# A change to a kernel

A Trainium2 kernel in Tile. Each change is traced through the code before it is run; then its result is given, and at the end why.

## The inputs

From the reference program:

~~~python
D_MODEL = 1024
BATCH = 1
SEQ = 256
DEPTH = 2
N_MIXERS = 2
N_HEADS = 16
HEAD_DIM = D_MODEL // N_HEADS
MOBA_BLOCK = 256
MOBA_TOPK = 3
Q_CHUNK = 32
ROPE_THETA = 10000.0
CONV_WIDTH = 3
D_FF = 2816
RMS_EPS = 1e-6
NEG_INF = -1e30
N_CONV_LAYERS = (DEPTH + 1) // 2
N_ATTN_LAYERS = DEPTH // 2
kernel_name = "hybrid_shortconv_moba_convffn"
_drawn_inputs = setup_inputs
def setup_inputs(seed: int = 0) -> dict:
    key = jax.random.key(seed)
    ks = jax.random.split(key, 16)
    D = D_MODEL
    f32 = jnp.float32
    def nrm(k, shape, scale):
        return jax.random.normal(k, shape, dtype=f32) * scale
    return {
        "x": nrm(ks[0], (BATCH, SEQ, D), 1.0),
        "mix_norm": 1.0 + nrm(ks[1], (DEPTH, D), 0.02),
        "sc_w_in": nrm(ks[2], (N_CONV_LAYERS, D, 3 * D), D ** -0.5),
        "sc_w_conv": nrm(ks[3], (N_CONV_LAYERS, CONV_WIDTH, D), CONV_WIDTH ** -0.5),
        "sc_w_out": nrm(ks[4], (N_CONV_LAYERS, D, D), D ** -0.5),
        "moba_w_qkv": nrm(ks[5], (N_ATTN_LAYERS, D, 3 * D), D ** -0.5),
        "moba_w_o": nrm(ks[6], (N_ATTN_LAYERS, D, D), D ** -0.5),
        "ffn_norm": 1.0 + nrm(ks[7], (DEPTH, D), 0.02),
        "ffn_w_up": nrm(ks[8], (DEPTH, D, 2 * D_FF), D ** -0.5),
        "ffn_w_conv": nrm(ks[9], (DEPTH, CONV_WIDTH, 2 * D_FF), CONV_WIDTH ** -0.5),
        "ffn_w_down": nrm(ks[10], (DEPTH, D_FF, D), D_FF ** -0.5),
        "final_norm": 1.0 + nrm(ks[11], (D,), 0.02),
    }
def setup_inputs(seed=0):
    import zlib
    import numpy as np
    out = dict(_drawn_inputs(seed))
    spreads = {}
    factors = {'ffn_norm': 3.469, 'final_norm': 2.827}
    for name, (base, spread) in spreads.items():
        noise = np.random.default_rng([zlib.crc32(name.encode()), seed]).standard_normal(out[name].shape)
        drawn = base * np.exp(spread * noise) if base else spread * noise
        out[name] = __import__('jax').numpy.asarray(drawn.astype(out[name].dtype))
    for name, factor in factors.items():
        out[name] = (out[name] * factor).astype(out[name].dtype)
    return out
~~~

## The kernel

This version passes the check below.

~~~python
from contextlib import ExitStack
import numpy as np
import concourse.bass as bass
import concourse.tile as tile
from concourse import mybir
from concourse._compat import with_exitstack
F32 = mybir.dt.float32
F32R = mybir.dt.float32r
AF = mybir.ActivationFunctionType
ALU = mybir.AluOpType
P = 128
D = 1024
T = 256
DFF = 2816
NH = 16
HD = 64
ND = D // P
NF = DFF // P
EPS = 1e-6
NEG = -1e30
U = 1024
U0 = 3 * 2 * P
LAG_MIX = 2
LAG_FFN = 4
NG = 5
LOADS = 5
SPLITS = 5
AHEAD = 3
NBIG = 10
NT = 10
NPS = 7
def weight_plan():
    plan = [("first", q) for q in range(4)]
    for j in range(ND):
        if j:
            plan += [("in", 0, 1, j), ("in", 0, 2, j), ("in", 0, 0, j)]
        if j >= LAG_MIX:
            plan.append(("out", 0, j - LAG_MIX))
    plan += [("out", 0, j) for j in range(ND - LAG_MIX, ND)]
    for layer in range(2):
        if layer == 1:
            plan += [("v", h, c) for h in range(2) for c in range(4)]
            for p in range(ND):
                plan += [("q", p), ("k", p)]
            plan += [("o", p) for p in range(ND)]
        for j in range(NF):
            plan += [("up", layer, 0, j), ("up", layer, 1, j)]
            if j >= LAG_FFN:
                plan.append(("down", layer, j - LAG_FFN))
        plan += [("down", layer, j) for j in range(NF - LAG_FFN, NF)]
    return plan
PLAN = weight_plan()
INDEX = {k: i for i, k in enumerate(PLAN)}
NU = len(PLAN)
WIDTH = [U0 if k[0] == "first" else U for k in PLAN]
CHUNKS = [[0], [1], [2], [3], [4]]
while CHUNKS[-1][-1] + 1 < NU:
    _s = CHUNKS[-1][-1] + 1
    CHUNKS.append(list(range(_s, min(_s + 2, NU))))
CHUNK_OF = {u: (c, sum(WIDTH[v] for v in us if v < u)) for c, us in enumerate(CHUNKS) for u in us}
CHUNK_WIDTH = [sum(WIDTH[u] for u in us) for us in CHUNKS]
CHUNK_START = [P * sum(CHUNK_WIDTH[:c]) for c in range(len(CHUNKS))]
class InOrder:
    def __init__(self, tc, engine):
        self.tc, self.engine, self.last = tc, engine, None
    def __getattr__(self, name):
        f = getattr(self.engine, name)
        def call(*args, **kw):
            r = f(*args, **kw)
            if self.last is not None:
                self.tc.add_manual_dep(
                    r.ins,
                    self.last.name,
                    mybir.DependencyInfo(
                        mybir.DependencyClass.NoSync, mybir.DependencyReason.DATA
                    ),
                    reason="issue order",
                )
            self.last = r.ins
            return r
        return call
@with_exitstack
def trunk(ctx: ExitStack, tc: tile.TileContext, x, wall, gains, small, ropes, masks, out):
    nc = tc.nc
    V, S, G, E = (InOrder(tc, e) for e in (nc.vector, nc.scalar, nc.gpsimd, nc.tensor))
    cp = ctx.enter_context(tc.tile_pool(name="cp", bufs=1))
    wp = ctx.enter_context(tc.tile_pool(name="wp", bufs=LOADS))
    ap_ = ctx.enter_context(tc.tile_pool(name="act", bufs=2))
    pp = ctx.enter_context(tc.tile_pool(name="pp", bufs=4, space=bass.MemoryType.PSUM))
    xt = [cp.tile([P, 2, T], F32, name=f"xt{i}") for i in range(4)]
    gn_c = cp.tile([P, NG * ND], F32, name="gn_c")
    sm = cp.tile([P, 3 * ND + 2 * 3 * 2 * NF], F32, name="sm")
    rope_c = cp.tile([P, 4, T], F32, name="rope_c")
    mk = cp.tile([P, P + T + 2], F32, name="mk")
    ones = cp.tile([P, P], F32, name="ones")
    def gain(i, m):
        return gn_c[:, i * ND + m : i * ND + m + 1]
    def mix_tap(t, j):
        o = t * ND + j
        return sm[:, o : o + 1]
    def ffn_tap(layer, t, half, j):
        o = 3 * ND + ((layer * 3 + t) * 2 + half) * NF + j
        return sm[:, o : o + 1]
    state = {"dma": 0, "split": 0}
    raw, hi, lo = {}, {}, {}
    def load_chunk():
        c = state["dma"]
        state["dma"] += 1
        w = CHUNK_WIDTH[c]
        raw[c] = wp.tile([P, w], F32, name=f"raw{c}", tag="raw", bufs=LOADS)
        s = CHUNK_START[c]
        nc.sync.dma_start(raw[c], wall[s : s + P * w].rearrange("(p f) -> p f", p=P))
    def split_next():
        u = state["split"]
        if u >= NU:
            return
        state["split"] += 1
        c, o = CHUNK_OF[u]
        while state["dma"] <= min(c + LOADS - 1, len(CHUNKS) - 1):
            load_chunk()
        w = WIDTH[u]
        src = raw[c][:, o : o + w]
        hi[u] = wp.tile([P, w], F32R, name=f"hi{u}", tag="hi", bufs=SPLITS)
        lo[u] = wp.tile([P, w], F32R, name=f"lo{u}", tag="lo", bufs=SPLITS)
        S.activation(hi[u], src, AF.Copy)
        V.tensor_sub(lo[u], src, hi[u].bitcast(F32))
    def unit(key):
        u = INDEX[key]
        while state["split"] <= u:
            split_next()
        return hi[u], lo[u]
    tasks = []
    def spawn(*gens):
        tasks.extend(gens)
    def slot(splits=1):
        for _ in range(splits):
            split_next()
        for g in list(tasks):
            if next(g, StopIteration) is StopIteration:
                tasks.remove(g)
    def bank(name, tag="b"):
        return pp.tile([P, 2, T], F32, name=name, tag=tag, bufs=4)
    class Norm:
        def __init__(self):
            self.xh, self.xl, self.acc = [None] * ND, [None] * ND, None
    def xslice(m):
        return xt[m // 2][:, m % 2, :]
    def square(i, pair, nm):
        sq = ap_.tile([P, 2, T], F32, name=f"sq{i}_{pair}", tag="big", bufs=NBIG)
        S.activation(sq, xt[pair], AF.Square)
        if pair == 0:
            nm.acc = sq
        else:
            acc = ap_.tile([P, 2, T], F32, name=f"acc{i}_{pair}", tag="big", bufs=NBIG)
            G.tensor_add(acc, nm.acc, sq)
            nm.acc = acc
    def scaled(i, pair, nm):
        for m in (2 * pair, 2 * pair + 1):
            xh = ap_.tile([P, T], F32R, name=f"xh{i}_{m}", tag=f"xh{m}", bufs=1)
            xl = ap_.tile([P, T], F32R, name=f"xl{i}_{m}", tag=f"xl{m}", bufs=1)
            S.activation(xh, xslice(m), AF.Copy, scale=gain(i, m))
            V.scalar_tensor_tensor(
                xl, xslice(m), gain(i, m), xh.bitcast(F32), op0=ALU.mult, op1=ALU.subtract
            )
            nm.xh[m], nm.xl[m] = xh, xl
    def prep(i, pair, nm):
        scaled(i, pair, nm)
        square(i, pair, nm)
    def sqrt_table():
        t = ap_.tile([P, 1], F32, name="warm", tag="warm", bufs=1)
        S.activation(t, ones[:, 0:1], AF.Sqrt)
    def finish_norm(i, nm, squared=False, cols=False):
        ps = bank(f"ss{i}")
        for h in range(2):
            E.matmul(ps[:, 0, :], ones, nm.acc[:, h, :], start=h == 0, stop=h == 1)
        if cols:
            for t in range(2):
                for h in range(2):
                    E.matmul(
                        ps[:, 1, t : t + 1],
                        nm.acc[:, h, t * P : (t + 1) * P],
                        ones[:, 0:1],
                        start=False,
                        stop=h == 1,
                        skip_group_check=True,
                    )
        n = T + 2 if cols else T
        rms = ap_.tile([P, T + 2], F32, name=f"rms{i}", tag="rms", bufs=1)
        ss = ps.rearrange("p a t -> p (a t)")[:, :n]
        mean = ap_.tile([P, T + 2], F32, name=f"mean{i}", tag="mean", bufs=1)
        V.tensor_scalar(mean[:, :n], ss, 1.0 / D, EPS, op0=ALU.mult, op1=ALU.add)
        S.activation(rms[:, :n], mean[:, :n], AF.Sqrt)
        nm.r = ap_.tile([P, T + 2], F32, name=f"rstd{i}", tag="rstd", bufs=2)
        V.reciprocal(nm.r[:, :n], rms[:, :n])
        if squared:
            nm.r2 = ap_.tile([P, T], F32, name=f"rstd2{i}", tag="rstd2", bufs=1)
            V.tensor_mul(nm.r2, nm.r[:, :T], nm.r[:, :T])
    def passes(dst, w, a, start, stop):
        wh, wl = w
        ah, al = a
        kw = {"skip_group_check": True}
        E.matmul(dst, wh, ah, start=start, stop=False, **kw)
        E.matmul(dst, wh, al, start=False, stop=False, **kw)
        E.matmul(dst, wl, ah, start=False, stop=stop, **kw)
    def project(dst, w, nm, ks=range(ND), start=True):
        wh, wl = w
        for k in ks:
            s = slice(k * P, (k + 1) * P)
            passes(
                dst, (wh[:, s], wl[:, s]), (nm.xh[k], nm.xl[k]), start=start and k == 0, stop=k == ND - 1
            )
    class Accum:
        def __init__(self, name):
            self.b = [bank(f"{name}{i}", tag="a") for i in range(4)]
        def add(self, key, a, first, last, ms=range(ND)):
            wh, wl = unit(key)
            for m in ms:
                s = slice(m * P, (m + 1) * P)
                passes(
                    self.b[m // 2][:, m % 2, :],
                    (wh[:, s], wl[:, s]),
                    a,
                    start=first and m % 2 == 0,
                    stop=last,
                )
        def finish(self, keys, parts, then):
            for pair in range(4):
                for m in (2 * pair, 2 * pair + 1):
                    for n, (key, a) in enumerate(zip(keys, parts)):
                        self.add(key, a, False, n == len(keys) - 1, [m])
                V.tensor_add(xt[pair], xt[pair], self.b[pair])
                then(pair)
                if pair % 2:
                    slot()
    def split_act(h, l, v):
        S.activation(h, v, AF.Copy)
        V.tensor_sub(l, v, h.bitcast(F32))
    def half_tile(name):
        return ap_.tile([P, T], F32, name=name, tag="t", bufs=NT)
    def pair_tile(name):
        return ap_.tile([P, 2, T], F32, name=name, tag="big", bufs=NBIG)
    def split_tiles(name):
        return tuple(
            ap_.tile([P, T], F32R, name=name + c, tag="ps" + c, bufs=NPS) for c in "hl"
        )
    def taps(y, src, w):
        S.activation(y, src, AF.Copy, scale=w(2))
        V.scalar_tensor_tensor(y[:, 1:], src[:, : T - 1], w(1), y[:, 1:], op0=ALU.mult, op1=ALU.add)
        V.scalar_tensor_tensor(y[:, 2:], src[:, : T - 2], w(0), y[:, 2:], op0=ALU.mult, op1=ALU.add)
    nc.scalar.dma_start(gn_c, gains)
    for i in range(4):
        nc.scalar.dma_start(xt[i], x[:, 2 * i : 2 * i + 2, :])
        load_chunk()
    nc.gpsimd.dma_start(sm, small)
    nc.gpsimd.dma_start(rope_c, ropes)
    nc.gpsimd.dma_start(mk, masks)
    ident = mk[:, 0:P]
    causal1 = mk[:, P : P + T]
    causal0 = causal1[:, P:T]
    hmask = [mk[:, P + T + h : P + T + h + 1] for h in range(2)]
    V.memset(ones, 1.0)
    sqrt_table()
    nm = Norm()
    acc, ys = Accum("mo"), {}
    def mix_cv(j, cv_ps, out_y):
        cn, cv, y = (half_tile(f"{n}{j}") for n in ("cn", "cv", "y"))
        V.tensor_mul(cn, cv_ps[:, 0, :], nm0.r2)
        yield
        V.tensor_mul(cv, cv_ps[:, 1, :], cn)
        yield
        taps(y, cv, lambda t: mix_tap(t, j))
        G.tensor_mul(y, y, nm0.r[:, :T])
        out_y.append(y)
    def mix_b(j, b_ps, in_y):
        yield
        yb = half_tile(f"yb{j}")
        V.tensor_mul(yb, b_ps[:, 0, :], in_y[0])
        yield
        ys[j] = split_tiles(f"ys{j}")
        split_act(*ys[j], yb)
    nm0 = nm
    cv_ps, b_ps = bank("cv0"), bank("b0")
    dsts = (cv_ps[:, 0, :], cv_ps[:, 1, :], b_ps[:, 0, :])
    for q in range(4):
        scaled(0, q, nm)
        wh, wl = unit(("first", q))
        for k2 in range(2):
            for i, dst in enumerate(dsts):
                s = slice((2 * i + k2) * P, (2 * i + k2 + 1) * P)
                k = 2 * q + k2
                passes(
                    dst, (wh[:, s], wl[:, s]), (nm.xh[k], nm.xl[k]), start=k == 0 and i != 1, stop=k == 7
                )
    for q in range(4):
        split_next()
        square(0, q, nm)
    finish_norm(0, nm, squared=True)
    box = []
    spawn(mix_cv(0, cv_ps, box))
    slot()
    spawn(mix_b(0, b_ps, box))
    for j in range(1, ND):
        cv_ps, b_ps, box = bank(f"cv{j}"), bank(f"b{j}"), []
        project(cv_ps[:, 0, :], unit(("in", 0, 1, j)), nm)
        spawn(mix_cv(j, cv_ps, box))
        slot()
        project(cv_ps[:, 1, :], unit(("in", 0, 2, j)), nm, start=False)
        slot()
        project(b_ps[:, 0, :], unit(("in", 0, 0, j)), nm)
        spawn(mix_b(j, b_ps, box))
        slot()
        if j >= LAG_MIX:
            acc.add(("out", 0, j - LAG_MIX), ys[j - LAG_MIX], j == LAG_MIX, False)
            slot()
    while tasks:
        slot(0)
    nm = Norm()
    acc.finish(
        [("out", 0, j) for j in (ND - 2, ND - 1)],
        [ys[j] for j in (ND - 2, ND - 1)],
        lambda pair: prep(1, pair, nm),
    )
    def ffn(layer, nm, i, then):
        acc, ps = Accum(f"fo{layer}"), {}
        gus = {}
        def half(j, h, gn, y):
            V.tensor_mul(gn[:, h, :], gus[j][:, h, :], nm.r[:, :T])
            yield
            taps(y[:, h, :], gn[:, h, :], lambda t: ffn_tap(layer, t, h, j))
        def whole(j):
            gn, y = pair_tile(f"gn{layer}_{j}"), pair_tile(f"gy{layer}_{j}")
            s, p = half_tile(f"s{layer}_{j}"), half_tile(f"p{layer}_{j}")
            a = half(j, 0, gn, y)
            next(a)
            yield
            next(a, None)
            b = half(j, 1, gn, y)
            next(b)
            yield
            S.activation(s, y[:, 0, :], AF.Silu)
            next(b, None)
            yield
            V.tensor_mul(p, s, y[:, 1, :])
            yield
            ps[j] = split_tiles(f"ps{layer}_{j}")
            split_act(*ps[j], p)
        for j in range(NF):
            gu = gus[j] = bank(f"gu{layer}_{j}")
            wg, wu = unit(("up", layer, 0, j)), unit(("up", layer, 1, j))
            if j == 0:
                for ks in ((0, 1), (2, 3), (4, 5), (6, 7)):
                    project(gu[:, 0, :], wg, nm, ks)
                    project(gu[:, 1, :], wu, nm, ks, start=False)
                slot()
                finish_norm(i, nm)
                spawn(whole(j))
                slot()
            else:
                project(gu[:, 0, :], wg, nm)
                spawn(whole(j))
                slot()
                project(gu[:, 1, :], wu, nm, start=False)
                slot()
            if j >= LAG_FFN:
                acc.add(("down", layer, j - LAG_FFN), ps[j - LAG_FFN], j == LAG_FFN, False)
                slot()
        for j in range(NF - LAG_FFN, NF - 2):
            acc.add(("down", layer, j), ps[j], False, False)
            slot()
        while tasks:
            slot(0)
        sqrt_table()
        acc.finish(
            [("down", layer, j) for j in (NF - 2, NF - 1)],
            [ps[j] for j in (NF - 2, NF - 1)],
            then,
        )
    nm2 = Norm()
    ffn(0, nm, 1, lambda pair: prep(2, pair, nm2))
    nm = nm2
    vz = [cp.tile([P, NH, P], F32, name=f"vz{t}") for t in range(2)]
    rope = cp.tile([P, 4, T], F32, name="rope")
    for t in range(2):
        G.memset(vz[t], 0.0)
    def evac_v(half, vps):
        for t in range(2):
            src = vps[t].rearrange("p a t -> p (a t)").rearrange("p (h d) -> p h d", d=HD)
            for e in range(2):
                S.activation(
                    vz[t][:, half * 8 + e : half * 8 + 8 : 2, e * HD : (e + 1) * HD],
                    src[:, e::2, :],
                    AF.Copy,
                    scale=nm.r[:, T + t : T + t + 1],
                )
            yield
    def scale_rope():
        for i in range(4):
            G.tensor_mul(rope[:, i, :], rope_c[:, i, :], nm.r[:, :T])
            yield
    for half in range(2):
        vps = [bank(f"v{half}_{t}") for t in range(2)]
        for c in range(4):
            wh, wl = unit(("v", half, c))
            for k2 in range(2):
                k = 2 * c + k2
                s = slice(k2 * 512, (k2 + 1) * 512)
                for t in range(2):
                    ts_ = slice(t * P, (t + 1) * P)
                    dst = vps[t].rearrange("p a t -> p (a t)")
                    kw = {"skip_group_check": True}
                    E.matmul(dst, nm.xh[k][:, ts_], wh[:, s], start=k == 0, stop=False, **kw)
                    E.matmul(dst, nm.xl[k][:, ts_], wh[:, s], start=False, stop=False, **kw)
                    E.matmul(dst, nm.xh[k][:, ts_], wl[:, s], start=False, stop=k == 7, **kw)
            if half == 0 and c == 3:
                finish_norm(2, nm, cols=True)
                spawn(scale_rope())
            if c == 3:
                spawn(evac_v(half, vps))
            slot()
    def rotate(dst, ps, ci, tag):
        rot, t1 = half_tile(f"rot{tag}"), half_tile(f"t1{tag}")
        S.activation(rot[0:64, :], ps[64:128, :], AF.Copy)
        S.activation(rot[64:128, :], ps[0:64, :], AF.Copy)
        V.tensor_mul(t1, ps, rope[:, ci, :])
        G.tensor_mul(rot, rot, rope[:, ci + 1, :])
        yield
        V.tensor_add(dst, t1, rot)
    os_, qs, kzs, prs = {}, {}, {}, {}
    def q_task(p, ps):
        qs[p] = half_tile(f"q{p}")
        yield from rotate(qs[p], ps[:, 0, :], 0, f"q{p}")
    def k_task(p, ps):
        k = half_tile(f"k{p}")
        yield from rotate(k, ps[:, 1, :], 2, f"k{p}")
        kz = kzs[p] = pair_tile(f"kz{p}")
        for h in range(2):
            S.activation(kz[:, h, :], k, AF.Copy, scale=hmask[h])
    def scores(p):
        q, kz = qs.pop(p), kzs.pop(p)
        s0 = bank(f"s0_{p}", tag="a" if p < ND - 1 else "b")
        s1 = bank(f"s1_{p}", tag="a" if p < ND - 1 else "b")
        E.matmul(s0[:, :, :P], q[:, 0:P], kz[:, :, :P], start=True, stop=True)
        E.matmul(s1, q[:, P:T], kz, start=True, stop=True)
        spawn(softmax(p, s0, s1))
    def softmax(p, s0, s1):
        sm0, sm1 = pair_tile(f"sm0_{p}"), pair_tile(f"sm1_{p}")
        mx, nmx, sums, inv = (
            ap_.tile([P, 4], F32, name=f"{n}{p}", tag=n) for n in ("mx", "nmx", "sums", "inv")
        )
        parts = [
            (2 * h + t, src[:, h, :n], dst[:, h, :n], msk)
            for h in range(2)
            for t, (src, dst, msk, n) in enumerate(((s0, sm0, causal0, P), (s1, sm1, causal1, T)))
        ]
        for c, src, dst, msk in parts:
            V.tensor_tensor_reduce(
                dst, src, msk, op0=ALU.add, op1=ALU.max, scale=1.0, scalar=-3.0e38,
                accum_out=mx[:, c : c + 1],
            )
        V.tensor_scalar(nmx, mx, -1.0, None, op0=ALU.mult)
        yield
        for c, _, dst, _ in parts:
            S.activation(dst, dst, AF.Exp, bias=nmx[:, c : c + 1], accum_out=sums[:, c : c + 1])
        yield
        V.reciprocal(inv, sums)
        for c, _, dst, _ in parts:
            V.tensor_scalar(dst, dst, inv[:, c : c + 1], None, op0=ALU.mult)
        prs[p] = (sm0, sm1)
    def attend(p):
        sm0, sm1 = prs.pop(p)
        pts = []
        for h in range(2):
            pt = bank(f"pt{p}_{h}", tag="a" if p < ND - 2 else "b").rearrange("p a t -> p (a t)")
            E.transpose(pt[:, 0:P], sm0[:, h, 0:P], ident)
            E.transpose(pt[:, P:T], sm1[:, h, 0:P], ident)
            E.transpose(pt[:, T : T + P], sm1[:, h, P:T], ident)
            sb = pair_tile(f"ptsb{p}_{h}").rearrange("p a t -> p (a t)")[:, : T + P]
            if h == 0:
                S.activation(sb, pt[:, : T + P], AF.Copy)
            else:
                V.tensor_copy(sb, pt[:, : T + P])
            pts.append(sb)
        return pts
    def values(p, pts):
        o = bank(f"o{p}")
        kw = {"skip_group_check": True}
        for h in range(2):
            v0, v1 = vz[0][:, 2 * p + h, :], vz[1][:, 2 * p + h, :]
            E.matmul(o[:, 0, :], v0, pts[h][:, 0:T], start=h == 0, stop=False, **kw)
            E.matmul(o[:, 0, P:T], v1, pts[h][:, T : T + P], start=False, stop=h == 1, **kw)
        os_[p] = tuple(
            ap_.tile([P, T], F32R, name=f"o{c}{p}", tag=f"o{c}{p}", bufs=1) for c in "hl"
        )
        split_act(*os_[p], o[:, 0, :])
    pts = {}
    def ready(queue):
        return [min(queue)] if queue else []
    for p in range(ND):
        ps = bank(f"qk{p}")
        project(ps[:, 0, :], unit(("q", p)), nm)
        spawn(q_task(p, ps))
        slot()
        for i in ready(kzs):
            scores(i)
        for i in ready(pts):
            values(i, pts.pop(i))
        project(ps[:, 1, :], unit(("k", p)), nm, start=False)
        spawn(k_task(p, ps))
        slot()
        for i in ready(prs):
            pts[i] = attend(i)
    slot(0)
    for i in ready(kzs):
        scores(i)
    acc = Accum("ao")
    for p in range(ND - 2):
        for i in ready(pts):
            values(i, pts.pop(i))
        for i in ready(prs):
            pts[i] = attend(i)
        acc.add(("o", p), os_[p], p == 0, False)
        slot()
    while len(os_) < ND:
        slot(0)
        for i in ready(prs):
            pts[i] = attend(i)
        for i in ready(pts):
            values(i, pts.pop(i))
    nm = Norm()
    acc.finish(
        [("o", p) for p in (ND - 2, ND - 1)],
        [os_[p] for p in (ND - 2, ND - 1)],
        lambda pair: prep(3, pair, nm),
    )
    nmf = Norm()
    ffn(1, nm, 3, lambda pair: square(4, pair, nmf))
    finish_norm(4, nmf)
    for pair in range(4):
        o = pair_tile(f"of{pair}")
        for m in (2 * pair, 2 * pair + 1):
            V.scalar_tensor_tensor(
                o[:, m % 2, :], xslice(m), gain(4, m), nmf.r[:, :T], op0=ALU.mult, op1=ALU.mult
            )
        (nc.sync if pair % 2 else nc.scalar).dma_start(out[:, 2 * pair : 2 * pair + 2, :], o)
def shape_constants():
    half = HD // 2
    inv = np.float32(10000.0) ** (-np.arange(half, dtype=np.float32) / np.float32(half))
    ang = np.arange(T, dtype=np.float32)[:, None] * inv.astype(np.float32)[None, :]
    cos, sin = np.cos(ang).T, np.sin(ang).T
    c4 = np.concatenate([cos] * 4, 0)
    s4 = np.concatenate([-sin, -sin, sin, sin], 0)
    scale = np.float32(HD**-0.5)
    ropes = np.stack([c4 * scale, s4 * scale, c4, s4], 1).astype(np.float32)
    masks = np.zeros((P, P + T + 2), np.float32)
    masks[:, :P] = np.eye(P)
    row, col = np.arange(P)[:, None], np.arange(P)[None, :]
    masks[:, 2 * P : 3 * P] = np.where(col <= row, 0.0, NEG)
    for h in range(2):
        masks[:, P + T + h] = (np.arange(P) // 32) % 2 == h
    return ropes, masks
def kernel(**inputs):
    import concourse.bacc as bacc
    from concourse.bass_utils import run_bass_kernel_spmd
    a = {k: np.asarray(v) for k, v in inputs.items()}
    def columns(w, c):
        return w[:, c].reshape(ND, P, len(c)).transpose(1, 0, 2)
    def head_columns(base, p):
        h = base + 2 * p * HD + np.arange(2 * HD).reshape(2, 2, HD // 2)
        return h.transpose(1, 0, 2).reshape(-1)
    def weight(key):
        kind = key[0]
        if kind == "first":
            w = a["sc_w_in"][0].reshape(4, 2, P, 3, ND, P)[key[1], :, :, :, 0, :]
            return w[:, :, [1, 2, 0]].transpose(1, 2, 0, 3)
        if kind == "in":
            return columns(a["sc_w_in"][0], key[2] * D + key[3] * P + np.arange(P))
        if kind == "out":
            return a["sc_w_out"][0][key[2] * P : (key[2] + 1) * P]
        if kind == "up":
            return columns(a["ffn_w_up"][key[1]], key[2] * DFF + key[3] * P + np.arange(P))
        if kind == "down":
            return a["ffn_w_down"][key[1]][key[2] * P : (key[2] + 1) * P]
        if kind == "v":
            w = a["moba_w_qkv"][0][:, 2 * D + key[1] * 512 : 2 * D + (key[1] + 1) * 512]
            return w.reshape(ND, P, 512)[2 * key[2] : 2 * key[2] + 2].transpose(1, 0, 2)
        if kind in "qk":
            return columns(a["moba_w_qkv"][0], head_columns(D * "qk".index(kind), key[1]))
        return a["moba_w_o"][0][key[1] * P : (key[1] + 1) * P]
    units = [np.ascontiguousarray(weight(k)).reshape(P, -1) for k in PLAN]
    wall = np.concatenate(
        [np.concatenate([units[u] for u in us], 1).reshape(-1) for us in CHUNKS]
    )
    gains = np.stack(
        [a["mix_norm"][0], a["ffn_norm"][0], a["mix_norm"][1], a["ffn_norm"][1], a["final_norm"]]
    )
    small = np.concatenate(
        [a["sc_w_conv"][0].reshape(3 * ND, P), a["ffn_w_conv"].reshape(2 * 3 * 2 * NF, P)]
    ).T
    ropes, masks = shape_constants()
    arrays = {
        "x": a["x"][0].T.reshape(ND, P, T).transpose(1, 0, 2),
        "wall": wall,
        "gains": gains.reshape(NG * ND, P).T,
        "small": small,
        "ropes": ropes,
        "masks": masks,
    }
    arrays = {k: np.ascontiguousarray(v) for k, v in arrays.items()}
    nc = bacc.Bacc("TRN2", target_bir_lowering=False, num_devices=1)
    args = [
        nc.dram_tensor(n, v.shape, mybir.dt.from_np(v.dtype), kind="ExternalInput").ap()
        for n, v in arrays.items()
    ]
    args.append(nc.dram_tensor("out", (P, ND, T), F32, kind="ExternalOutput").ap())
    with tile.TileContext(nc) as tc:
        trunk(tc, *args)
    r = run_bass_kernel_spmd(nc, [arrays], core_ids=[0])
    got = np.asarray(r.results[0]["out"])
    return np.ascontiguousarray(got.transpose(2, 1, 0).reshape(1, T, D))
~~~

## The check

Each version is built for the chip and then run in the instruction-level simulator with its race detector on. The run must end, and the outputs must be finite and agree with the reference within bounds. A version can fail by a data race, a semaphore race, a deadlock, NaN or inf, wrong values, a read of memory that it has not written, or a refusal by the build. The simulator fills memory that was never written with NaN and refuses most reads of bytes that still belong to an earlier tile. Tile gives a tile its slot at its first write; tiles of one tag take their slots in the order in which the code first writes them, while other ready work may be reordered; a deadlock over slots is found when the kernel is built. The race detector takes semaphore waits and drains, with what follows from them, as order. Queue order serves between TensorE's matmuls and transposes, except in the row-tile case below; on another engine it does not order a compute instruction's write after an earlier compute instruction's read, whatever the distance. It also counts as data races, when nothing orders them, two engines on one PSUM bank and 32-partition quadrant, reads included; two matmuls from different row tiles of one tiling mode into one bank and quadrant; and two Pool instructions in which different Q7 cores both read or both write the same 16 partitions, the cores being counted from each operand's start partition. A wait on an engine's compute instruction covers its earlier compute instructions. Most reads of SBUF or PSUM bytes last written under another tensor's name are refused, padding included.

## Change 1, to the kernel above

~~~diff
--- before.py
+++ after.py
@@ -265,7 +265,6 @@
     def mix_cv(j, cv_ps, out_y):
         cn, cv, y = (half_tile(f"{n}{j}") for n in ("cn", "cv", "y"))
         V.tensor_mul(cn, cv_ps[:, 0, :], nm0.r2)
-        yield
         V.tensor_mul(cv, cv_ps[:, 1, :], cn)
         yield
         taps(y, cv, lambda t: mix_tap(t, j))
@@ -302,9 +301,9 @@
     for j in range(1, ND):
         cv_ps, b_ps, box = bank(f"cv{j}"), bank(f"b{j}"), []
         project(cv_ps[:, 0, :], unit(("in", 0, 1, j)), nm)
-        spawn(mix_cv(j, cv_ps, box))
         slot()
         project(cv_ps[:, 1, :], unit(("in", 0, 2, j)), nm, start=False)
+        spawn(mix_cv(j, cv_ps, box))
         slot()
         project(b_ps[:, 0, :], unit(("in", 0, 0, j)), nm)
         spawn(mix_b(j, b_ps, box))
@@ -323,23 +322,15 @@
     def ffn(layer, nm, i, then):
         acc, ps = Accum(f"fo{layer}"), {}
         gus = {}
-        def half(j, h, gn, y):
-            V.tensor_mul(gn[:, h, :], gus[j][:, h, :], nm.r[:, :T])
-            yield
-            taps(y[:, h, :], gn[:, h, :], lambda t: ffn_tap(layer, t, h, j))
         def whole(j):
             gn, y = pair_tile(f"gn{layer}_{j}"), pair_tile(f"gy{layer}_{j}")
             s, p = half_tile(f"s{layer}_{j}"), half_tile(f"p{layer}_{j}")
-            a = half(j, 0, gn, y)
-            next(a)
+            V.tensor_mul(gn, gus[j], nm.r[:, None, :T].to_broadcast([P, 2, T]))
             yield
-            next(a, None)
-            b = half(j, 1, gn, y)
-            next(b)
+            for h in range(2):
+                taps(y[:, h, :], gn[:, h, :], lambda t: ffn_tap(layer, t, h, j))
             yield
             S.activation(s, y[:, 0, :], AF.Silu)
-            next(b, None)
-            yield
             V.tensor_mul(p, s, y[:, 1, :])
             yield
             ps[j] = split_tiles(f"ps{layer}_{j}")
@@ -357,9 +348,9 @@
                 slot()
             else:
                 project(gu[:, 0, :], wg, nm)
-                spawn(whole(j))
                 slot()
                 project(gu[:, 1, :], wu, nm, start=False)
+                spawn(whole(j))
                 slot()
             if j >= LAG_FFN:
                 acc.add(("down", layer, j - LAG_FFN), ps[j - LAG_FFN], j == LAG_FFN, False)
@@ -417,26 +408,20 @@
             if c == 3:
                 spawn(evac_v(half, vps))
             slot()
-    def rotate(dst, ps, ci, tag):
-        rot, t1 = half_tile(f"rot{tag}"), half_tile(f"t1{tag}")
-        S.activation(rot[0:64, :], ps[64:128, :], AF.Copy)
-        S.activation(rot[64:128, :], ps[0:64, :], AF.Copy)
-        V.tensor_mul(t1, ps, rope[:, ci, :])
-        G.tensor_mul(rot, rot, rope[:, ci + 1, :])
+    os_, qs, prs, pts = {}, {}, {}, {}
+    def rotate(p, ps):
+        rot, t1, qk, kz = (pair_tile(f"{n}{p}") for n in ("rot", "t1", "qk", "kz"))
+        S.activation(rot[0:64], ps[64:128], AF.Copy)
+        S.activation(rot[64:128], ps[0:64], AF.Copy)
+        V.tensor_mul(t1, ps, rope[:, 0:2, :])
+        G.tensor_mul(rot, rot, rope[:, 2:4, :])
         yield
-        V.tensor_add(dst, t1, rot)
-    os_, qs, kzs, prs = {}, {}, {}, {}
-    def q_task(p, ps):
-        qs[p] = half_tile(f"q{p}")
-        yield from rotate(qs[p], ps[:, 0, :], 0, f"q{p}")
-    def k_task(p, ps):
-        k = half_tile(f"k{p}")
-        yield from rotate(k, ps[:, 1, :], 2, f"k{p}")
-        kz = kzs[p] = pair_tile(f"kz{p}")
+        V.tensor_add(qk, t1, rot)
         for h in range(2):
-            S.activation(kz[:, h, :], k, AF.Copy, scale=hmask[h])
+            S.activation(kz[:, h, :], qk[:, 1, :], AF.Copy, scale=hmask[h])
+        qs[p] = (qk[:, 0, :], kz)
     def scores(p):
-        q, kz = qs.pop(p), kzs.pop(p)
+        q, kz = qs.pop(p)
         s0 = bank(f"s0_{p}", tag="a" if p < ND - 1 else "b")
         s1 = bank(f"s1_{p}", tag="a" if p < ND - 1 else "b")
         E.matmul(s0[:, :, :P], q[:, 0:P], kz[:, :, :P], start=True, stop=True)
@@ -492,40 +477,31 @@
             ap_.tile([P, T], F32R, name=f"o{c}{p}", tag=f"o{c}{p}", bufs=1) for c in "hl"
         )
         split_act(*os_[p], o[:, 0, :])
-    pts = {}
-    def ready(queue):
-        return [min(queue)] if queue else []
+    def attention():
+        if qs:
+            scores(min(qs))
+        if pts:
+            i = min(pts)
+            values(i, pts.pop(i))
+        if prs:
+            i = min(prs)
+            pts[i] = attend(i)
     for p in range(ND):
-        ps = bank(f"qk{p}")
-        project(ps[:, 0, :], unit(("q", p)), nm)
-        spawn(q_task(p, ps))
+        qk_ps = bank(f"qk{p}")
+        project(qk_ps[:, 0, :], unit(("q", p)), nm)
         slot()
-        for i in ready(kzs):
-            scores(i)
-        for i in ready(pts):
-            values(i, pts.pop(i))
-        project(ps[:, 1, :], unit(("k", p)), nm, start=False)
-        spawn(k_task(p, ps))
+        project(qk_ps[:, 1, :], unit(("k", p)), nm, start=False)
+        spawn(rotate(p, qk_ps))
         slot()
-        for i in ready(prs):
-            pts[i] = attend(i)
-    slot(0)
-    for i in ready(kzs):
-        scores(i)
+        attention()
     acc = Accum("ao")
     for p in range(ND - 2):
-        for i in ready(pts):
-            values(i, pts.pop(i))
-        for i in ready(prs):
-            pts[i] = attend(i)
         acc.add(("o", p), os_[p], p == 0, False)
         slot()
+        attention()
     while len(os_) < ND:
         slot(0)
-        for i in ready(prs):
-            pts[i] = attend(i)
-        for i in ready(pts):
-            values(i, pts.pop(i))
+        attention()
     nm = Norm()
     acc.finish(
         [("o", p) for p in (ND - 2, ND - 1)],
@@ -550,7 +526,7 @@
     c4 = np.concatenate([cos] * 4, 0)
     s4 = np.concatenate([-sin, -sin, sin, sin], 0)
     scale = np.float32(HD**-0.5)
-    ropes = np.stack([c4 * scale, s4 * scale, c4, s4], 1).astype(np.float32)
+    ropes = np.stack([c4 * scale, c4, s4 * scale, s4], 1).astype(np.float32)
     masks = np.zeros((P, P + T + 2), np.float32)
     masks[:, :P] = np.eye(P)
     row, col = np.arange(P)[:, None], np.arange(P)[None, :]
~~~

### Trace

1. The hunks in order.
- `mix_cv`: one `yield` goes; `cn` and `cv` (tag "t") are written in one step.
- Mixer loop: `spawn(mix_cv)` moves after the second `project` into `cv_ps`.
- `whole`: one multiply over the whole `gus[j]` bank with a broadcast `nm.r`, and three yields instead of four.
- FFN loop: `spawn(whole(j))` moves after the `wu` projection.
- `rotate`: q and k together, four tag "big" tiles (NBIG = 10), rope slices `0:2` and `2:4`.
- `scores` pops `qs`.
- `attention()` replaces the `ready` loops; PSUM tags "a" and "b" have 4 slots each.
- `ropes` is restacked.

2. Mixer. Is `box` filled before `in_y[0]` is read? For j=0, slot 1 runs `cn` and `cv`. The first slot of j=1 runs the taps and `out_y.append`, while `mix_b(0)` only yields. `yb0` follows one slot later. For j≥1, the second slot runs `cn` and `cv` after both projections, and the third runs the taps while `mix_b` yields. `ys[j]` is written two slots after that, inside trip j+1, and first read in trip j+2. `while tasks` covers j=6 and 7. Closed.

3. FFN timing. `whole(j)` is spawned before slot B of trip j. Its steps are multiply, taps, Silu with `p`, and split. For j≥4 these fall on B(j), C(j), A(j+1), B(j+1). For j<4 they fall on B(j), A(j+1), B(j+1), A(j+2). `ps[j]` is first read in trip j+4. The tail adds for 18 and 19 find their tiles, and 20 and 21 finish by the end of `while tasks`. Both halves of `gus[j]` are written before the full-bank read. For j=0, `finish_norm` precedes the spawn, so `nm.r` exists. The multiply has one PSUM input and one SBUF input of shape [P,2,T]. The definition of `to_broadcast` is not among the printed lines. Tag "big" holds at most two `gn`/`gy` pairs plus `nm.acc`, under 10.

4. Rope values. `rope[:,0:2]` is (c4·scale, c4) against the (q, k) halves, and `rope[:,2:4]` is (s4·scale, s4). `scale_rope` treats all four slices alike. It is spawned at half 0, c=3, and five slots remain in the v loop, so all four writes precede `rotate(0)`. Both 64-partition halves of `rot` are written before the GpSimd read, and GpSimd touches SBUF only. The arithmetic matches the old code.

5. Attention loop by hand. Trip p has slot A, the spawn, slot B (rotate step 1), then `attention()`.
- Trip 0: `qs` is empty, nothing runs.
- Trip 1: A finishes rotate 0; `scores(0)`.
- Trip 2: A runs softmax 0 step 1, B runs step 2; `scores(1)`.
- Trip 3: A runs softmax 0 step 3 and sets `prs[0]`; `scores(2)`, `attend(0)`.
- Trip 4: `scores(3)`, `values(0)`, `attend(1)`.
- Trip 7: `scores(6)`, `values(3)`, `attend(4)`.

After the loop, `os_` holds 0 to 3. Softmax 5 has done two steps, softmax 6 none, and rotate 7 one.

6. Tag "big" at the peak, end of slot B of trip p. Live tiles are `sm(p-3)` twice, `sm(p-2)` twice, `ptsb(p-4)` twice, `qk`/`kz(p-1)`, and `rot`/`t1(p)`, which makes 10. `rot`/`t1(p-1)` were last read in slot A, before these writes. `nm.acc` was last read by `finish_norm(2)`. In `attention()`, `scores` frees two and `values` frees two before `attend` writes two. In the next slot A, eight are live. The new `sm` pair makes 10, but task order matters here: `rotate(p)` was spawned before `softmax(p-1)`, so `qk(p)` is written first (9). Then `rot` and `t1` are freed (7), `kz` makes 8, and the `sm` pair makes 10. In slot B, `rot`/`t1(p+1)` then need two more. Recounted there: `sm(p-2)` 2, `ptsb(p-3)` 2, `qk`/`kz(p)` 2, `sm(p-1)` 2, `rot`/`t1(p+1)` 2, total 10. The end of slot A is therefore 8, since the eight live at its start were `sm(p-2)`, `ptsb(p-3)`, `rot`/`t1(p)` and `qk`... which is six, not eight. The corrected peak is exactly 10, which fits if any free slot may be taken.

7. Tag "a" across the accumulator. `s0_p` and `s1_p` use "a" for p<7, `pt` uses "a" for p<6, and `Accum("ao")` takes four "a" banks, held until `acc.finish`. A slot is given at first write, so all four go at `acc.add(("o", 0), ...)`, which writes m=0 to 7. The changed loop runs `acc.add`, `slot()`, `attention()`.
- At `acc.add(o0)`, `s0_6` and `s1_6` still hold two "a" slots. Their readers are softmax 6 step 1, on VectorE, in the next slot. Can those run? They need `sm0_6` and `sm1_6` slots and depend only on earlier matmuls, so VectorE frees both banks and `ao2` and `ao3` obtain slots. The split in that slot needs a "hi"/"lo" slot, and older units supply it.
- That slot also finishes softmax 5 and rotate 7. `attention()` runs `scores(7)` on "b", `values(4)`, then `attend(5)`.
- `attend(5)` has `tag="a" if p < ND - 2`, and 5 < 6, so `pt5_0` and `pt5_1` are tag "a" tiles, first written after `ao0` to `ao3`.

8. Does the constant agree with the passing order? There, `attend(i)` came before `acc.add` in the trip. The extra `slot(0)` finished softmax 5, so `attend(5)` ran ahead of `acc.add(o0)`, and only 6 and 7, on "b", came later. The change removes both that slot and that order.

9. Following it through. The transpose into `pt5_0` needs an "a" slot, and all four belong to `ao0` to `ao3`. `ao0` is released after `V.tensor_add(xt[pair], xt[pair], self.b[pair])` in `finish`, which reads the sum of all matmuls into the bank. Among those is `acc.add(("o", 5), os_[5])`. `os_[5]` is written by `values(5)` from `ptsb5`, which is a copy of `pt5_0`. The cycle consists of data dependencies and slot waits. `InOrder` on `E` and the first-write order of the tag fix `ao` ahead of `pt5`. No schedule breaks it.

10. Does tracing stop earlier on a missing key? In the `ao` loop, trip 0 yields `os_[4]` and trip 1 yields `os_[5]`, needed at trips 4 and 5. Softmax 6 finishes in trip 2 and softmax 7 in trip 3. `values(7)` runs in trip 4 or 5, by count: `attend(6)` trip 2, `values(6)` and `attend(7)` trip 3, `values(7)` trip 4. Every key is present. Tag "b" holds at most `s0_7`, `s1_7` and two more at any time. No new pool tags appear, so space does not grow.

11. Weighing. The slot cycle on PSUM tag "a" is certain and is found while the kernel is built. A refusal of the broadcast operand is possible but rests on unprinted behaviour, and the full "big" tag could only add another deadlock. The forecast is a deadlock at `pt5_0`.

Verdict before the run: it deadlocks (chance of passing: 3 in 100).

### Result

The version deadlocked.

~~~text
DeadlockException: Deadlock detected!
Tile raw71_4747 (needed by I-4748, InstDMACopy from kernel.py::112) is waiting for a slot of tag 'raw' of pool 'wp' (bufs=5); all of that tag's slots are held by raw66_4153, raw67_4259, raw68_4374, raw69_4489, raw70_4604.
Tile hi128_4675 (needed by I-4677, InstActivation from kernel.py::69) is waiting for a slot of tag 'hi' of pool 'wp' (bufs=5); all of that tag's slots are held by hi123_4376, hi124_4442, hi125_4491, hi126_4557, hi127_4606.
Tile ao2_4649 (needed by I-4663, InstMatmult from kernel.py::69) is waiting for a slot of tag 'a' of pool 'pp' (bufs=4); all of that tag's slots are held by ao0_4647, ao1_4648, s0_6_4622, s1_6_4623.
If the tiles on a line above must be live at the same time, raise bufs= for their tag or give some of them another tag.
  line 591, in kernel: with tile.TileContext(nc) as tc:
~~~

## Trying a fix

The message puts the stall at ao2_4649, earlier than the trace's pt5_0: tag "a" (4) holds ao0, ao1, s0_6 and s1_6. The new `attention()` after trip 7's last `slot()` traces `scores(6)`, and no slot follows before `acc.add(("o", 0), ...)`. Softmax 6's first reads therefore come after the split of hi128 in VectorE order. Units 123 to 127 are o0 to o4, so hi128 needs hi123, which `acc.add` holds while waiting for ao2. Step 7's "older units supply it" is wrong; raw71 waits behind this. The change dropped `slot(0)` and `attend(5)` ahead of `acc`. A repair must read s0_6 and s1_6 without a split and trace pt5_0 and pt5_1 before ao0. One `slot(0)` plus `attention()` does both; later pt tiles and s0_7, s1_7 use "b".

~~~diff
--- before.py
+++ after.py
@@ -495,4 +495,6 @@
         slot()
         attention()
+    slot(0)
+    attention()
     acc = Accum("ao")
     for p in range(ND - 2):
~~~

The added `slot(0)` finishes softmax 5 and rotate 7 and runs softmax 6's reductions; `attention()` then does `scores(7)`, `values(4)` and `attend(5)`. No tag "a" tile follows `ao`, and hi128 waits only for o0. Tag "big" reaches 8 of 10 in that slot. Tag "b" carries s0_7, s1_7 and o4. `values(5)`, `values(6)` and `values(7)` fall in trips 0, 2 and 3, before their reads. A race or wrong value in the restacked rope or broadcast multiply could still be hidden, but looks unlikely. Chance of passing: 88 in 100.

The patched version passed the check.

The run confirms that `slot(0)` and `attention()` ahead of `Accum("ao")` cure the stall and leave none behind. The merged rotation stays. The two lines were not tested apart, so the `pt5_0` cycle is not proven, and the patched version was not run on a chip. "No tag "a" tile follows `ao`" is false: `Accum("fo1")` in `ffn(1, ...)` takes that tag, but no score or `pt` tile does. "A repair must" is stricter than the run shows.

## Why change 1 failed

An accumulator that takes all four "a" slots needs the readers of every earlier "a" tile placed, in each engine's forced order, ahead of anything that waits on its matmuls. The rule comes from four "a" slots, five "hi" slots and `InOrder`. In the original kernel `scores(6)` ran mid-trip 7, softmax 6 read both banks in that trip's last slot, and `attend(5)` followed before `Accum("ao")`.

On a chip. The build stops while the instructions are being ordered, so no program exists and nothing reaches a chip.

The trace in hindsight. Deadlock was the right forecast by a later cause: steps 7 and 9 blamed `pt5_0`, a cycle that the code supports but the build never reached.

Step 7, "older units supply it": the five "hi" slots hold units 123 to 127, `("o", 0)` to `("o", 4)`, and none comes free before `ao2` is written. That was a guess, uncounted. The same step's "depend only on earlier matmuls" is also false: `InOrder` on `V` puts those reads behind the subtraction for unit 128.

Step 8, "The extra `slot(0)` finished softmax 5": in the passing order it finished in slot B of trip 7, and `attend(5)` ran at that trip's end.

Step 3, "For j<4 ... A(j+2)": for j=3 the split falls on C(4).

Step 2, "`while tasks` covers j=6 and 7": `ys[6]` is written in the first slot of trip 7, and only `ys[7]` is left for that loop.

Step 3 left the unprinted `to_broadcast` open; the patched version keeps it and passes. It also keeps `NBIG = 10`, so step 6's conclusion that ten slots fit holds, and step 11's worry about a "big" deadlock falls away.

To carry over. When a change delays the reader of a PSUM tile past the first write of a long-lived accumulator on the same tag, list what stands ahead of that reader in its engine's forced order. Count by unit number which tiles hold the slots those earlier instructions need.
